# A change to a kernel

A Trainium2 kernel in raw Bass. Each change is traced through the code before it is run; then its result is given, and at the end why.

## The inputs

From the reference program:

~~~python
D_MODEL = 2048
BATCH = 1
SEQ = 256
DEPTH = 2
CTX_LEN = 256
GRID_W = 64
D_MIX = D_MODEL
HEAD_DIM = 128
ATTN_W = D_MIX // 2
N_HEADS = ATTN_W // HEAD_DIM
N_KV_HEADS = 2
GQA_GROUP = N_HEADS // N_KV_HEADS
KV_W = N_KV_HEADS * HEAD_DIM
POOL_W = D_MIX // 4
POOL_WINDOWS = (2, 4, 8, 16)
POOL_GROUPS = len(POOL_WINDOWS)
POOL_GC = POOL_W // POOL_GROUPS
FOURIER_W = D_MIX - ATTN_W - POOL_W
FOURIER_GROUPS = 4
FOURIER_GC = FOURIER_W // FOURIER_GROUPS
OFF_Q = 0
OFF_K = OFF_Q + ATTN_W
OFF_V = OFF_K + KV_W
OFF_POOL = OFF_V + KV_W
OFF_FOURIER = OFF_POOL + POOL_W
OFF_GATE = OFF_FOURIER + FOURIER_W
IN_W = OFF_GATE + D_MIX
Q_BLOCK = 128
ROPE_THETA = 10000.0
AXIS_ROT = HEAD_DIM // 2
EPS = 1e-6
CHUNK = 64
N_EVEN = (DEPTH + 1) // 2
N_ODD = DEPTH // 2
ROPE_THETA_2 = 500000.0
NORM_EPS = 1e-5
A_HEADS = 8
A_HEAD_DIM = 128
A_ROPE_DIM = A_HEAD_DIM // 4
A_NOPE_DIM = A_HEAD_DIM - A_ROPE_DIM
A_V_DIM = 128
A_WIDTH = A_HEADS * A_V_DIM
A_Q_RANK = 512
A_KV_RANK = 256
def setup_inputs(seed=0):
    out = dict(first_inputs(seed))
    for name, value in second_inputs(seed + 1).items():
        if name != "x":
            out[name + "_2"] = value
    return out
def setup_inputs(seed=0):
    import zlib
    import numpy as np
    out = dict(_drawn_inputs(seed))
    spreads = {}
    factors = {'ctx': 2.764,
     'ada_b': 3.637,
     'norm_g': 4.535,
     'q_norm_g': 8.0,
     'k_norm_g': 8.0,
     'pool_scale': 6.022,
     'norm_xattn_2': 8.0,
     'norm_mem_2': 8.0,
     'final_norm_2': 8.079,
     'dsa_cq_norm_2': 3.866,
     'dsa_ckv_norm_2': 8.0,
     'dsa_kidx_norm_2': 3.577,
     'rwkv_w2_2': 3.572,
     'rwkv_a0_2': 3.548,
     'rwkv_k_k_2': 8.0,
     'rwkv_k_a_2': 6.28,
     'rwkv_ln_w_2': 6.966,
     'rwkv_ln_b_2': 7.308,
     's5_lam_re_2': 64.0,
     's5_lam_im_2': 22.056,
     's5_log_dt_2': 25.08,
     's5_b_re_2': 30.808,
     's5_b_im_2': 31.312,
     's5_c_re_2': 30.896,
     's5_c_im_2': 30.944,
     's5_b_glu_2': 39.678,
     'norm_ffn_2': 4.637}
    for name, (base, spread) in spreads.items():
        noise = np.random.default_rng([zlib.crc32(name.encode()), seed]).standard_normal(out[name].shape)
        drawn = base * np.exp(spread * noise) if base else spread * noise
        out[name] = jnp.asarray(drawn.astype(out[name].dtype))
    for name, factor in factors.items():
        out[name] = (out[name] * factor).astype(out[name].dtype)
    return out
~~~

## The kernel

This version passes the check below. Parts that the changes do not touch are left out, as marked.

~~~python
import numpy as np
import concourse.bass as bass
from concourse import mybir
from contextlib import ExitStack
F = mybir.dt.float32
FR = mybir.dt.float32r
I32 = mybir.dt.int32
ACT = mybir.ActivationFunctionType
ALU = mybir.AluOpType
AX = mybir.AxisListType
P = 128
RING = 3
# ... lines 13 to 17 left out
        self.sem, self.n, self.at = sem, 0, {}
    def up(self, key=None, by=1):
        self.n += by
        if key is not None:
            self.at[key] = self.n
        return self.sem, by
    def of(self, key):
        return self.sem, self.at.get(key, 1)
# ... lines 26 to 29 left out
        self.do, self.met = do, {}
    def wait_ge(self, sem, value):
        if value > self.met.get(sem.name, 0):
            self.met[sem.name] = value
            self.do.wait_ge(sem, value)
class Count:
    def matmul(self, *a, **k):
        return self
# ... lines 38 to 40 left out
class Banks:
    def __init__(self, banks):
        self.banks, self.i, self.free = banks, 0, [None] * len(banks)
    def take(self, sig, key):
        j = self.i % len(self.banks)
        self.i += 1
        was, self.free[j] = self.free[j], (sig, key)
        return self.banks[j], (was[0].of(was[1]) if was else (sig.sem, 0))
    def part(self, a, b):
        p = Banks(self.banks[a:b])
        p.free = self.free[a:b]
        return p
# ... lines 53 to 58 left out
def r3(ap, k):
    return ap.rearrange("p (k t) -> p k t", k=k)
class K:
    def __init__(self, nc, ctx, D, at, cat):
# ... lines 63 to 66 left out
        self.act, self.dve, self.gps = sem("act_result"), sem("dve_result"), sem("pool_result")
# ... lines 68 to 73 left out
        self.ps = [ctx.enter_context(nc.psum_tensor(f"ps{i}", [P, 512], F)) for i in range(8)]
# ... lines 75 to 92 left out
        self.sq = [self.scr[:, 1024:2048], self.scr[:, 3072:4096]]
# ... lines 94 to 96 left out
        self.at, self.cat = at, cat
# ... lines 98 to 111 left out
        self.bank = {}
# ... lines 113 to 116 left out
        self.slabs, self.piece, self.raw, self.first, self.out_by = [], [], {}, {}, []
# ... lines 118 to 268 left out
def pe_tile(K, p, op, opkey, freed, side=None, every=4, order=None):
# ... lines 270 to 316 left out
def act_part(K, op, opkey, k, src):
    K.a.do.activation(part(op, 0, k, src), src, ACT.Copy).then_inc(*K.act.up((*opkey, k)))
def dve_part(K, op, opkey, k, src):
    K.v.wait_ge(*K.act.of((*opkey, k)))
    K.v.do.tensor_tensor(part(op, 1, k, src), src, part(op, 0, k, src).bitcast(F), ALU.subtract).then_inc(*K.dve.up((*opkey, k)))
def pe_norm(K, key, kt):
    pe = K.pe
    b, was = K.xb.take(K.act, (*key, "std"))
    K.bank[key] = b
    pe.wait_ge(*was)
    for k in range(kt):
        pe.wait_ge(*(K.dve if k % 2 else K.act).of((*key, "sq", k)))
        t = pe.do.matmul(b[:, 0:256], K.ones, K.sq[k // 4 % 2][:, k % 4 * 256:k % 4 * 256 + 256], start=k == 0, stop=k == kt - 1)
        if k % 4 == 3 or k == kt - 1:
            t.then_inc(*K.prod.up((*key, "sq", k // 4)))
def act_norm_sum(K, key, src, kt, D, eps):
    a = K.a
    for k in range(0, kt, 2):
        if k >= 8:
            a.wait_ge(*K.prod.of((*key, "sq", k // 4 - 2)))
        a.do.activation(K.sq[k // 4 % 2][:, k % 4 * 256:k % 4 * 256 + 256], src(k), ACT.Square).then_inc(*K.act.up((*key, "sq", k)))
    a.wait_ge(*K.prod.of((*key, "sq", (kt - 1) // 4)))
    a.do.activation(K.rstd, K.bank[key][:, 0:256], ACT.Sqrt, bias=K.eps[eps], scale=1.0 / D).then_inc(*K.act.up((*key, "std")))
def dve_norm_sum(K, key, src, kt):
    v = K.v
    for k in range(1, kt, 2):
        if k >= 8:
            v.wait_ge(*K.prod.of((*key, "sq", k // 4 - 2)))
        v.do.tensor_tensor(K.sq[k // 4 % 2][:, k % 4 * 256:k % 4 * 256 + 256], src(k), src(k), ALU.mult).then_inc(*K.dve.up((*key, "sq", k)))
# ... lines 346 to 362 left out
def dve_shifted(K, op, opkey, k, y, shift):
    K.v.wait_ge(*K.act.of((*opkey, k)))
    K.v.do.scalar_tensor_tensor(out=half(op, 1, k), in0=y, scalar=shift(k), in1=half(op, 0, k).bitcast(F), op0=ALU.add,
                                op1=ALU.subtract).then_inc(*K.dve.up((*opkey, k)))
# ... lines 367 to 370 left out
        v.do.scalar_tensor_tensor(out=dst(k), in0=src(k), scalar=gain(k), in1=K.rstd, op0=ALU.mult,
                                  op1=ALU.mult).then_inc(*K.dve.up((*key, "y", k)))
def adder(K, key):
    return K.gps if key in (("nf", 0), ("nf", 1)) else K.dve
def act_square(K, key, k, src, z=0, gain=1.0):
# ... lines 376 to 378 left out
    a.do.activation(K.sqr[z][k % 2] if k else K.acc[z], src, ACT.Square, scale=gain).then_inc(*K.act.up((*key, "sq", k)))
def dve_square(K, key, k, z=0):
    v = K.v
    if k:
        v.wait_ge(*K.act.of((*key, "sq", k)))
# ... lines 384 to 386 left out
def pool_square(K, key, k):
    g = K.g
    g.wait_ge(*K.act.of((*key, "sq", k)))
    if k > 1:
        g.wait_ge(*K.gps.of((*key, "acc", k - 1)))
    g.do.tensor_tensor(K.acc[0], K.acc[0], K.sqr[0][k % 2], ALU.add).then_inc(*K.gps.up((*key, "acc", k)))
def pe_total(K, key, z=0):
    pe = K.pe
    b, was = K.xb.take(K.act, (*key, "std"))
    K.bank[key] = b
# ... lines 397 to 410 left out
    K.a.do.activation(half(op, 0, k), src, ACT.Identity, scale=gain).then_inc(*K.act.up((*opkey, k)))
def dve_scaled(K, op, opkey, k, src, gain):
    K.v.wait_ge(*K.act.of((*opkey, k)))
    K.v.do.scalar_tensor_tensor(out=half(op, 1, k), in0=src, scalar=gain, in1=half(op, 0, k).bitcast(F), op0=ALU.mult,
                                op1=ALU.subtract).then_inc(*K.dve.up((*opkey, k)))
# ... lines 416 to 445 left out
def act_turn(K, h, n, qt):
# ... lines 447 to 450 left out
    a.do.activation(h.pt(n)[:, 0:j, qt * P:(qt + 1) * P], r3(K.bank[h.key("pt", n, qt)][:, 0:h.nk], j),
                    ACT.Copy).then_inc(*K.act.up(h.key("ptc", n, qt)))
# ... lines 453 to 463 left out
def dve_max(K, h, n, qt, mask=None):
# ... lines 465 to 478 left out
def act_exp(K, h, n, qt, masked=False):
# ... lines 480 to 487 left out
    a.do.activation(h.p(n, qt), x, ACT.Exp, bias=st[:, 1:2], scale=SC, accum_out=st[:, 2:3]).then_inc(*K.act.up(h.key("ex", n, qt)))
# ... lines 489 to 498 left out
    K.X = r3(K.place("x1", K.low, 8192), 16)
    K.M = r3(K.place("m", o, 4096), 16)
    K.cst = K.place("const1", o + 4096, 1920)
    o += 4096 + 1920
    con = lambda n: K.cst[:, K.cat[n][0]:K.cat[n][0] + K.cat[n][1]]
    K.cos1, K.sin1, K.perm1, K.csc = con("cos1"), con("sin1"), con("perm1"), con("csc")
    K.cn, K.snneg = r3(con("cn"), 2), r3(con("snneg"), 2)
    ada = K.place("ada", o + 4736, 304)
    K.ada = [ada[:, 96 * i:96 * i + 96].rearrange("p (k s) -> p k s", s=2) for i in range(2)]
    K.sil = ada[:, 0:16]
    K.gsc = ada[:, 192:224].rearrange("p (k s) -> p k s", s=2)
    K.sc, K.sel = ada[:, 224:286], ada[:, 288:290]
    K.fgn = K.sil
    K.KT = r3(K.place("kt", o, 1024), 2)
    K.VT = K.place("vt", o + 1024, 1024).rearrange("p (t d) -> p t d", t=4)
    z = K.place("z", o + 2048, 1920)
    K.qb = [z[:, 256 * i:256 * i + 256] for i in range(3)]
    K.zb = [z[:, 640 * i:640 * i + 640] for i in range(3)]
    K.fw = K.place("fw", o + 3968, 512)
    K.r2 = K.place("r2", o + 4480, 256)
    scr = K.scr
    K.tq = scr[:, 0:256]
    K.tsq = [scr[:, 256:512], scr[:, 512:768]]
    K.row = scr[:, 768:1024]
    K.fb = [scr[:, 1024 + 256 * i:1280 + 256 * i] for i in range(4)]
    K.sg = [scr[:, 3072:3328], scr[:, 3328:3584]]
    K.ub = [scr[:, 2048 + 512 * i:2560 + 512 * i] for i in range(4)]
    K.vb = [scr[:, 1024:1280], scr[:, 1280:1536]]
# ... lines 527 to 570 left out
    K.bank[key] = b
# ... lines 572 to 592 left out
        K.turning = None
# ... lines 594 to 597 left out
        K.turning = K.fills[K.fill[p]]
def before(l, c):
    return (l, c - 1) if c else (0, 23) if l else None
def act_row(K, l, c):
# ... lines 602 to 605 left out
    a.do.activation(K.row, K.bank["ada", l, c][:, 0:256], ACT.Copy).then_inc(*K.act.up(("row", l, c)))
# ... lines 607 to 633 left out
def act_norm1_parts(K, l, s):
# ... lines 635 to 639 left out
    for k in range(16):
        a.wait_ge(*K.dve.of(("n1", l, s, "y", k)))
        a.do.activation(half(K.opa, 0, k), K.M[:, k, :], ACT.Identity, bias=sh(k)).then_inc(*K.act.up(("h", l, s, k)))
# ... lines 643 to 657 left out
        v.do.scalar_tensor_tensor(out=K.M[:, k, :], in0=x_at(K, s)(k), scalar=K.gsc[:, k, s:s + 1], in1=K.rstd, op0=ALU.mult,
                                  op1=ALU.mult).then_inc(*K.dve.up(("n1", l, s, "y", k)))
# ... lines 660 to 779 left out
def act_gates(K, l, s):
    a, p = K.a, K.first["gate", l, s]
    act_feed(K, p)
    for n in range(16):
# ... lines 784 to 787 left out
        a.do.activation(K.sg[n % 2], K.M[:, n, :], ACT.Sigmoid).then_inc(*K.act.up(("gate", l, s, n)))
# ... lines 789 to 800 left out
def act_small(K, what, l, s, n):
# ... lines 802 to 806 left out
    a.do.activation(u[:, 0:w], K.bank[(what + "1", *t)][:, 0:w], ACT.Copy).then_inc(*K.act.up((what + "1", *t)))
# ... lines 808 to 812 left out
    a.do.activation(K.fb[2 + n % 2], K.bank[(what + "2", *t)][:, 0:256], ACT.Copy).then_inc(*K.act.up((what + "2", *t)))
def dve_gates(K, l, s):
    v, p = K.v, K.first["gate", l, s]
    dve_feed(K, p)
    for n in range(16):
        dve_feed(K, ahead(K, p + n))
        dve_sum(K, p + n, K.M[:, n, :]).then_inc(*K.dve.up(("gsum", l, s, n)))
        v.wait_ge(*K.act.of(("gate", l, s, n)))
        v.do.tensor_tensor(K.M[:, n, :], K.M[:, n, :], K.sg[n % 2], ALU.mult).then_inc(*K.dve.up(("gate", l, s, n)))
# ... lines 822 to 837 left out
def dve_small(K, what, l, s, n):
# ... lines 839 to 842 left out
    if what == "pool":
        v.do.scalar_tensor_tensor(out=m, in0=b, scalar=K.col(f"ps{l}", n), in1=m, op0=ALU.mult, op1=ALU.mult).then_inc(*K.dve.up(("pool3", *t)))
# ... lines 845 to 877 left out
    v.do.scalar_tensor_tensor(out=buf, in0=buf, scalar=gain, in1=K.r2, op0=ALU.mult, op1=ALU.mult).then_inc(*K.dve.up(("hnorm", *t, n)))
def dve_rotate(K, t, n, buf):
# ... lines 880 to 885 left out
    v.do.tensor_tensor(buf, buf, K.tq, ALU.add).then_inc(*K.dve.up(("rot", *t, n)))
# ... lines 887 to 940 left out
def act_vturn(K, l, s, n):
    K.a.wait_ge(*K.prod.of(("vv", l, s, n)))
    K.a.do.activation(K.VT[:, 2 * s:2 * s + 2, P * n:P * n + P], r3(K.bank["vv", l, s, n][:, 0:256], 2),
                      ACT.Copy).then_inc(*K.act.up(("vv", l, s, n)))
# ... lines 945 to 996 left out
def pe_heads(K, l, s, h, i):
# ... lines 998 to 1008 left out
    if 0 <= i - 3 < 8:
        n = i - 3
        for qt in range(2):
# ... lines 1012 to 1014 left out
            pe.wait_ge(*K.dve.of((("hnorm" if s else "rot"), *t, n)))
# ... lines 1016 to 1049 left out
def dve_queries(K, l, s):
    v, t, h = K.v, ("q", l, s), heads1(K, l, s)
    for i in range(13):
# ... lines 1053 to 1058 left out
        for k in mix_ready(l, i) if i > 10 else []:
            dve_part(K, K.opa, ("mix", l, s), k, K.M[:, k, :])
        if 0 <= i - 5 < 8:
            n = i - 5
            v.wait_ge(*K.prod.of(h.key("pv", n)))
            v.do.tensor_tensor(K.M[:, n, :], K.bank[h.key("pv", n)][:, 0:256], K.M[:, n, :], ALU.mult).then_inc(*K.dve.up(h.key("out", n)))
        if 0 <= i - 3 < 8:
            for qt in range(2):
                dve_max(K, h, i - 3, qt)
            for k in mix_ready(l, i):
                dve_part(K, K.opa, ("mix", l, s), k, K.M[:, k, :])
# ... lines 1070 to 1092 left out
def act_wout(K, l, s):
# ... lines 1094 to 1096 left out
    else:
        a.wait_ge(*K.dve.of(("att", l, s, "out", 7)))
        a.do.activation(K.sqr[0][0], K.M[:, 0, :], ACT.Copy).then_inc(*K.act.up("mix0"))
        for k in range(15, -1, -1):
# ... lines 1101 to 1104 left out
            act_part(K, K.opb, ("mix", l, s), k, K.M[:, k, :] if k else K.sqr[0][0])
# ... lines 1106 to 1110 left out
def dve_wout(K, l, s):
    v, p = K.v, K.first["wout", l, s]
    v.wait_ge(*K.dve.of(("att", l, s, "out", 7)))
    if l == 0:
        dve_part(K, K.opa, ("mix", l, s), 7, K.M[:, 7, :])
    else:
        for k in range(15, -1, -1):
            dve_part(K, K.opb, ("mix", l, s), k, K.M[:, k, :] if k else K.sqr[0][0])
# ... lines 1119 to 1121 left out
    elif l:
# ... lines 1123 to 1142 left out
        K.turning = (0, c)
# ... lines 1144 to 1193 left out
def places2(K):
    K.x = r3(K.place("x2", K.low, 4096), 16)
    K.mixw = K.place("mix", K.low + 4096, 4096)
    K.mix = r3(K.mixw, 16)
    o = K.rest
    K.opb = K.place("opb", o, 8192, FR)
    ev = K.place("even", o, 8960)
    K.R, K.KK, K.VV = (r3(ev[:, 2048 * i:2048 * i + 2048], 8) for i in range(3))
    K.LO = r3(ev[:, 6144:6912], 3)
    K.cq, K.ckv, K.kid, K.kro = r3(ev[:, 6912:7936], 4), r3(ev[:, 7936:8448], 2), ev[:, 8448:8704], ev[:, 8704:8960]
    K.spare = ev[:, 6912:8960]
    K.rr, K.omu = K.scr[:, 3072:3328], K.scr[:, 3328:3355]
    K.ht = [K.scr[:, 0:256], K.scr[:, 256:512]]
    q = 12288
    d = K.place("dsa", q + 8192, 7168)
    K.wk = d[:, 0:1024]
    K.ckvT = r3(d[:, 3072:3584], 2)
    K.q8, K.qi = r3(d[:, 1024:3072], 8), r3(d[:, 3584:5632], 8)
    K.SC, K.NEG = r3(d[:, 5632:6144], 2), r3(d[:, 6144:6656], 2)
    K.rot = [d[:, 6656 + 256 * i:6912 + 256 * i] for i in range(2)]
    dc, e = K.mixw[:, 2048:2820], K.scr
    K.dc, K.tab = dc, K.mixw[:, 2820:3844].rearrange("p (a b t) -> p a b t", a=2, b=2)
    K.permA, K.permI, K.inv, K.allow = dc[:, 0:P], dc[:, P:256], dc[:, 256:260], r3(dc[:, 260:772], 2)
    K.an, K.turns, K.iota = (e[:, 512 + 256 * i:768 + 256 * i] for i in range(3))
    K.sqd, K.rsd = [e[:, 1280 + 256 * i:1536 + 256 * i] for i in range(4)], [e[:, 2304 + 256 * i:2560 + 256 * i] for i in range(3)]
    K.sfi, K.wix = e[:, 3360:3362], r3(e[:, 3392:3424], 2)
    w = K.place("rwkv", q, 16384)
    i0 = K.piece[K.first["mixout", 0]][4]
    K.lent = {i0: ("kkn", 3), i0 + 1: ("oc", 3), i0 + 2: ("oc", 3)}
    lora, ra, rb = (K.ring[:, i % RING, :] for i in K.lent)
    eight = lambda a, k: r3(a[:, 512 * k:512 * k + 512], 8)
    K.lwA, K.aaA, K.kkA = ([eight(w, 4 * a + n) for n in range(4)] for a in range(3))
    K.by_chunk = [w[:, 2048 * a:2048 * a + 2048].rearrange("p (n i t) -> p i n t", n=4, i=8) for a in range(3)]
    K.L, K.Wi = w[:, 6144:6656], eight(w[:, 6656:7168], 0)
    K.Wp = w[:, 7168:7688].rearrange("p (i t) -> p i t", i=8)
    u = w[:, 8192:16384]
    K.LW = r3(lora[:, 0:3072], 3)
    K.A, K.RW = ([eight(u[:, a:a + 1024], d) for a in (7168, 0, 1024)] for d in range(2))
    K.BR, K.KA, K.KR = ([eight(u[:, a:a + 1536], d) for a in (2048, 5632)] for d in range(3))
    K.gg = [eight(u, 7 + n) for n in range(4)]
    K.gg_by = u[:, 3584:5632].rearrange("p (n i t) -> p i n t", n=4, i=8)
    K.VTc, K.BTc, K.KTc = ([eight(ra, 2 * a + d) for d in range(2)] for a in range(3))
    K.cmask = ra[:, 3584:4096]
    K.S, K.Ss, K.Rb, K.Ub = [eight(rb, d) for d in range(2)], eight(rb, 2), eight(rb, 3), eight(rb, 4)
    K.Pd, K.Qd, K.X0, K.X1, K.Tt, K.Px, K.oc, K.osq = (eight(K.scr, d) for d in range(8))
    K.rkb, K.T = ([eight(K.spare, 2 * d + a) for d in range(2)] for a in range(2))
    K.kksq = r3(w[:, 6144:8192], 8)
    K.rc = rc = K.place("rwkc", o + 8960, 1920)
    m = lambda d: rc[:, 64 * d:64 * d + 64]
    K.mU, K.mUi, K.u16, K.l16, K.l32, K.l64, K.i64 = (m(d) for d in range(7))
    K.b64, K.ind, K.spread = rc[:, 448:576], rc[:, 576:832].rearrange("p (i h) -> p i h", i=8), rc[0:32, 832:1856]
# ... lines 1245 to 1257 left out
    u5 = K.place("s5u", o, 11056)
    K.U = r3(u5[:, 0:4096], 16)
    K.row5 = [u5[:, 8192 + 1024 * i:9216 + 1024 * i] for i in range(2)]
    K.BT5 = K.row5
    e = u5[:, 10240:11056]
    K.ph5, K.r45, K.lre5, K.lim5, K.fr5, K.fi5 = (e[:, 64 * i:64 * i + 64] for i in range(6))
    K.half5, K.io5 = [e[:, 384:386], e[:, 386:388]], e[:, 456:712]
    f = K.place("s5", q, 16384)
    rot = lambda a, x, n, w: [a[:, x + w * i:x + w * i + w] for i in range(n)]
    z = (K.first["odin"] + 14) % 2 * 4096
    K.TC, K.TB = [K.mixw, f[:, 4096 - z:8192 - z]], [u5[:, 4096:8192], f[:, z:z + 4096]]
    K.an5 = rot(u5, 8192, 2, 512)
    K.K5, K.aq, K.at5 = K.scr[:, 0:1536], K.scr[:, 1536:2048], K.scr[:, 2048:2560]
    K.sq5, K.wv5 = rot(K.scr, 2560, 2, 256), rot(K.scr, 3072, 2, 512)
# ... lines 1272 to 1279 stand in the diff
def pe_evin(K):
    for n in range(35):
        side = None if n else pe_totals(K, ("nf",), ("nm", 0))
        pe_tile(K, K.first["evin"] + n, K.opa, ("nm", 0, "h"), (K.dve, ("evs", n)), side, 6)
        pe_dsa_ahead(K, n)
def shifted(K, n):
    m = 32 if n == 34 else P
    d = (K.R, K.KK, K.VV)[n // 8 - 1][:, n % 8, :] if n < 32 else K.LO[0:m, n - 32, :]
    mu = K.col("mu", n - 8) if n < 32 else K.col("mul", n - 32)
    return d, K.ht[n % 2][0:m], mu[0:m], K.omu[0:m, n - 8:n - 7]
# ... lines 1290 to 1358 left out
def pe_dsa_ahead(K, n):
    pe = K.pe
    if n in (9, 11, 13):
# ... lines 1362 to 1366 left out
        pe.wait_ge(*K.act.of((key, "sq")))
# ... lines 1368 to 1387 left out
def act_dsa_ahead(K, n):
# ... lines 1389 to 1394 left out
    if n in (8, 10, 12):
        key, src, _, _ = dsa_norms(K)[(n - 8) // 2]
        a.wait_ge(*K.dve.of(("evn", {8: 3, 10: 5, 12: 6}[n])))
        for k, x in enumerate(src):
            a.do.activation(K.sqd[k], x, ACT.Square).then_inc(*K.act.up((key, "sq")))
    if n == 20:
        a.wait_ge(*K.load["dsac"].of("dsac"))
        a.wait_ge(*K.prod.of("wix"))
        a.do.activation(K.wix, r3(K.bank["wix"][:, 0:256], 2)[:, :, 32:48], ACT.Copy, scale=1.0 / 32).then_inc(*K.act.up("wix"))
        a.do.activation(K.kro, K.kro, ACT.Copy, scale=K.inv[:, 2:3]).then_inc(*K.act.up("kro"))
    if n in (23, 28):
        i = (n - 23) // 5
        a.wait_ge(*K.dve.of(("angle", i)))
        a.do.activation(dsa_tables(K)[2 * i + 1], K.an, ACT.Sin).then_inc(*K.act.up())
        a.do.activation(K.turns, K.an, ACT.Sin, scale=0.5).then_inc(*K.act.up(("sine", i)))
def dve_dsa_ahead(K, n):
    v, an, y, tab = K.v, K.an, K.turns, dsa_tables(K)
# ... lines 1412 to 1427 left out
    for i in range(2):
        m = n - 19 - 5 * i
        if m == 0:
            v.wait_ge(*K.dve.now())
            v.do.tensor_scalar(an, K.iota, K.sfi[:, 1:2], K.inv[:, i:i + 1], ALU.add, ALU.mult).then_inc(*K.dve.up())
            v.wait_ge(*K.dve.now())
            v.do.tensor_scalar(y, an, float(1 / (2 * np.pi)), MAG, ALU.mult, ALU.add).then_inc(*K.dve.up())
# ... lines 1435 to 1437 left out
        if m in (1, 2):
            for cc in ((C1,), (C2, C3))[m - 1]:
                v.wait_ge(*K.dve.now())
                v.do.scalar_tensor_tensor(out=an, in0=y, scalar=-cc, in1=an, op0=ALU.mult, op1=ALU.add).then_inc(*K.dve.up())
        if m == 3:
            v.wait_ge(*K.dve.now())
            v.do.tensor_scalar(an, an, 3.1415925, -3.1415925, ALU.min, ALU.max).then_inc(*K.dve.up(("angle", i)))
# ... lines 1445 to 1450 left out
    if n in (32, 33):
# ... lines 1452 to 1454 left out
        v.do.tensor_tensor(an, K.bank[key][:, 0:256], sin, ALU.mult).then_inc(*K.dve.up((*key, "sin")))
        v.do.tensor_tensor(buf, buf, cos, ALU.mult).then_inc(*K.dve.up())
        v.wait_ge(*K.dve.now())
        v.do.tensor_tensor(buf, buf, an, ALU.add).then_inc(*K.dve.up((*key, "done")))
def rotated(K):
    return K.rot
# ... lines 1461 to 1599 left out
def act_dsa(K):
# ... lines 1601 to 1603 left out
    a.do.activation(K.ckvT.rearrange("p a b -> p (a b)"), K.bank["ckvT"][:, 0:512], ACT.Copy).then_inc(*K.act.up("ckvT"))
    for n in range(11):
        if n < 8:
            a.wait_ge(*K.prod.of(done_of("qidx", n)))
            a.do.activation(K.qi[:, n, :], K.bank["qidx", n][:, 0:256], ACT.Copy).then_inc(*K.act.up(("qidx", n)))
# ... lines 1609 to 1618 left out
    for n in range(8):
        a.wait_ge(*K.prod.of(done_of("uq", n)))
        a.do.activation(K.q8[:, n, :], K.bank["uq", n][:, 0:256], ACT.Copy).then_inc(*K.act.up(("uq", n)))
# ... lines 1622 to 1624 left out
    for i in range(13):
        if i < 8:
# ... lines 1627 to 1631 left out
            a.do.activation(ql(K, i), K.bank["lat", i][:, 0:512], ACT.Copy).then_inc(*K.act.up(("lat", i)))
# ... lines 1633 to 1638 left out
        if 0 <= i - 3 < 8:
# ... lines 1640 to 1643 left out
            a.do.activation(olat(K, n), K.bank[h.key("pv", n)][:, 0:512], ACT.Copy).then_inc(*K.act.up(("ol", n)))
# ... lines 1645 to 1681 left out
def dve_select(K):
    v = K.v
    def of(qt):
        return K.SC[:, qt, :], K.m8[:, qt, :], *(K.scr[:, 1536 + 1024 * qt + 256 * i:1792 + 1024 * qt + 256 * i] for i in range(4))
    def at(key, qt):
# ... lines 1687 to 1751 left out
def pe_bank(K, banks, key, freed):
    b, was = banks.take(*freed)
    K.bank[key] = b
    K.pe.wait_ge(*was)
    return b
# ... lines 1757 to 1774 left out
def pe_columns(K):
# ... lines 1776 to 1778 left out
    for j in range(4):
        bs = [pe_bank(K, K.wide, ("p" + name, j), (K.act, (name, 2 * j + 1))) for name in ("lw", "aa")]
# ... lines 1781 to 1823 left out
def act_columns(K):
# ... lines 1825 to 1831 left out
    for j in range(4):
        a.wait_ge(*K.prod.of(("pgg", j)))
        for i in range(2):
            a.do.activation(K.gg_by[:, 2 * j + i, :, :], r3(K.bank["pgg", j][:, 256 * i:256 * i + 256], 4),
                            ACT.Copy).then_inc(*K.act.up(("gg", j)))
# ... lines 1837 to 1861 left out
def act_prepare(K, n):
# ... lines 1863 to 1880 left out
    for i in range(8):
        a.do.activation(K.rkb[n % 2][:, i, :], chunk_of(K.R, n)[:, i, :], ACT.Copy, scale=K.col("r_k", i)).then_inc(*K.act.up(("Rr", n)))
# ... lines 1883 to 1929 left out
def act_turned(K, n):
    a = K.a
    for name, dst in (("VT", K.VTc), (None, None), ("BT", K.BTc), ("KT", K.KTc)):
        yield
        if name:
            a.wait_ge(*K.prod.of(("p" + name, n)))
            a.do.activation(dst[n % 2], bank8(K, ("p" + name, n)), ACT.Copy).then_inc(*K.act.up((name, n)))
# ... lines 1937 to 2005 left out
def act_inverse(K, n):
# ... lines 2007 to 2010 left out
    a.do.activation(K.Pd, bank8(K, ("P2", n)), ACT.Copy).then_inc(*K.act.up(("Pd", n, 1)))
    a.do.activation(K.Qd, bank8(K, ("Q2", n)), ACT.Copy).then_inc(*K.act.up(("Qd", n, 1)))
    yield
    a.wait_ge(*K.prod.of(("P4", n)))
    a.do.activation(K.Qd, bank8(K, ("Q4", n)), ACT.Copy).then_inc(*K.act.up(("Qd", n, 2)))
    a.do.activation(K.Pd, bank8(K, ("P4", n)), ACT.Copy).then_inc(*K.act.up(("Pd", n, 2)))
    yield
    a.wait_ge(*K.prod.of(("P4T", n)))
    a.do.activation(K.Qd, bank8(K, ("Q8", n)), ACT.Copy).then_inc(*K.act.up(("Qd", n, 3)))
    yield
    yield
    for j in range(2):
        a.wait_ge(*K.prod.of(("pTt", n, j)))
        a.do.activation(K.Tt, bank8(K, ("pTt", n, j)), ACT.Copy).then_inc(*K.act.up(("Tt", n, j)))
        a.wait_ge(*K.prod.of(("pPx", n, j)))
        a.do.activation(K.Px, bank8(K, ("pPx", n, j)), ACT.Copy).then_inc(*K.act.up(("Px", n, j)))
# ... lines 2027 to 2060 left out
def pe_chunk(K, n):
# ... lines 2062 to 2087 left out
    pe_by_head_onto(K, K.bank["po", n], K.BR[d], K.Ub, last=True).then_inc(*K.prod.up(("po", n)))
    yield
def act_chunk(K, n):
    a = K.a
    for name, dst in (("Rb", K.Rb), ("Ub", K.Ub)):
        a.wait_ge(*K.prod.of(("p" + name, n)))
        a.do.activation(dst, bank8(K, ("p" + name, n)), ACT.Copy).then_inc(*K.act.up((name, n)))
# ... lines 2095 to 2127 left out
def dve_finish(K, n):
# ... lines 2129 to 2134 left out
    v.do.tensor_tensor(oc, bank8(K, ("po", n)), along(K.omean), ALU.subtract).then_inc(*K.dve.up(("oc", n)))
# ... lines 2136 to 2333 left out
def act_xvturn(K, l, n):
    K.a.wait_ge(*K.prod.of(("xv", l, n)))
    K.a.do.activation(K.VX[:, :, P * n:P * n + P], r3(K.bank["xv", l, n][:, 0:256], 2), ACT.Copy).then_inc(*K.act.up(("xv", l, n)))
# ... lines 2337 to 2472 left out
def act_s5_columns(K):
# ... lines 2474 to 2487 left out
    a.do.activation(K.lamT, K.bank["lamT"][0:64, 0:256], ACT.Copy).then_inc(*K.act.up("lamT"))
def dve_s5_columns(K):
# ... lines 2490 to 2549 left out
    tt(fi, fi, x, ALU.subtract)
    tt(fi, fi, ph2, ALU.mult, "fi")
def dve_s5_table(K, j):
# ... lines 2553 to 2560 left out
    if which == "c":
        over = lambda a: a[:, :, None].broadcast_to([P, 64, 16])
        a, b = (over(K.lre5), over(K.lim5)) if j else (over(K.fr5), over(K.fi5))
# ... lines 2564 to 2574 left out
    for c in range(2):
        v.do.tensor_tensor(dst[c], src[c], a, ALU.mult).then_inc(*K.dve.up())
        yield
        for h in range(2):
            s = slice(g // 2 * h, g // 2 * h + g // 2)
# ... lines 2580 to 2582 left out
            v.do.tensor_tensor(dst[c][:, s], dst[c][:, s], T, ALU.add if c else ALU.subtract).then_inc(*K.dve.up(("table", j)))
            yield
def act_s5_pads(K, j):
# ... lines 2586 to 2589 left out
    for u in range(4 * j, 4 * j + 4):
# ... lines 2591 to 2594 left out
        for q in range(2):
# ... lines 2596 to 2601 left out
            a.do.activation(o, i, ACT.Copy, scale=K.half5[which == "b"][:, q:q + 1]).then_inc(*K.act.up(("pad", u)))
# ... lines 2603 to 2619 left out
def pool_s5_rows_back(K):
# ... lines 2621 to 2623 left out
    for c in range(2):
        for r in range(4):
            for q in range(2):
                at = 32 * r + 16 * q
                rows = K.D["s5lam"].rearrange("(m r) (c q t) -> r c q m t", r=4, c=2, q=2)[r, c, q]
                g.do.dma_start(K.row5[c][at:at + 16, :].rearrange("p (m t) -> p m t", m=16),
                               rows[None].broadcast_to([16, 16, 64])).then_inc(*K.load["row5"].up("row5", 16))
# ... lines 2631 to 2682 left out
def pool_odin(K):
    g, p = K.g, K.first["odin"]
# ... lines 2685 to 2700 left out
    for rt in K.rt5:
        g.do.memset(r3(rt, 4)[:, :, 0:1], 0.0).then_inc(*K.gps.up("zeros"))
    pool_s5_angle(K, 1)
    pool_feed(K, p + 15)
def sp_s5_tables(K):
    sp, p = K.sp, K.first["odin"]
# ... lines 2707 to 2711 left out
    sp.wait_ge(*K.prod.of(("z5", 3)))
    load_b(K, sp, 2)
    sp.wait_ge(*K.prod.of(("y5", 3)))
    load_c(K, sp, 2)
    sp.wait_ge(*K.prod.of(("z5", 7)))
    load_b(K, sp, 3)
    sp.wait_ge(*K.prod.of(("y5", 7)))
    load_c(K, sp, 3)
ORDER_K = {0: 2, 3: 3, 6: 1, 9: 0}
def pe_odin(K):
    for n in range(16):
        side = None if n else pe_totals(K, ("nm", 1))
        pe_tile(K, K.first["odin"] + n, K.opa, ("nm", 1, "h"), (K.dve, ("us", n)), side, 6)
# ... lines 2725 to 2733 stand in the diff
    pe = K.pe
    b, was = K.xb.take(K.act, ("K", s))
    K.bank["K", s] = b
    pe.wait_ge(*was)
    pe.wait_ge(*K.load["kc"].of(("kc", s)))
    pe.wait_ge(*K.act.of(("bt", s)))
    C = K.TC[0].rearrange("p (k j c i) -> p k j c i", k=4, j=16, c=2)
    B = K.BT5[s % 2].rearrange("p (c j i) -> p c j i", c=2, j=16)
    for m in range(4):
        for c in range(2):
            for q in range(4):
                t = pe.do.matmul(b[32 * q:32 * q + 32, 96 * m:96 * m + 96], B[:, c, 4 * m + q, :], C[:, 0:3, 4 * m + q, c, :],
                                 start=c == 0, stop=c == 1)
    t.then_inc(*K.prod.up(("K", s)))
def act_odin(K):
    a, p = K.a, K.first["odin"]
    for n in range(16):
# ... lines 2751 to 2753 left out
        if n in ORDER_K:
            s = ORDER_K[n]
            a.wait_ge(*K.load["bt%d" % (s % 2)].of(("bt", s)))
            a.do.activation(K.BT5[s % 2][:, 512:1024], K.BT5[s % 2][:, 512:1024], ACT.Copy, scale=-1.0).then_inc(*K.act.up(("bt", s)))
        if n - 1 in ORDER_K:
            s = ORDER_K[n - 1]
            a.wait_ge(*K.prod.of(("K", s)))
            a.do.activation(K.K5[:, 384 * s:384 * s + 384], K.bank["K", s][:, 0:384], ACT.Copy).then_inc(*K.act.up(("K", s)))
# ... lines 2762 to 2765 left out
def dve_odin(K):
    v, p, steps = K.v, K.first["odin"], dve_s5(K)
# ... lines 2768 to 2778 left out
def pool_s5_angle(K, m):
# ... lines 2780 to 2783 left out
    else:
        g.wait_ge(*K.gps.of(("angle5", m - 1)))
    four = in_fours(K.io5)[:, :, 0][:, None, None, :].broadcast_to([P, 2, 4, 64])
    turn = of_step(K.ph5, 2 * m, 2)[:, :, :, None].broadcast_to([P, 2, 4, 64])
    g.do.tensor_tensor(K.aq.rearrange("p (d m k) -> p d m k", d=2, m=4), four, turn, ALU.mult).then_inc(*K.gps.up(("turn5", m)))
    g.wait_ge(*K.act.of(("whole5", m)))
    g.do.tensor_scalar(K.at5, K.at5, -MAG, None, ALU.add).then_inc(*K.gps.up())
    g.wait_ge(*K.gps.now())
    if m >= 2:
        g.wait_ge(*K.act.of(("tab", 2 * m - 3)))
    g.do.tensor_tensor(K.an5[m % 2], K.aq, K.at5, ALU.subtract).then_inc(*K.gps.up(("angle5", m)))
def act_s5_whole(K, m):
# ... lines 2796 to 2808 stand in the diff
    a.do.activation(sq, sq, ACT.Square).then_inc(*K.act.up())
    if n >= 3:
        a.wait_ge(*K.dve.of(("w", n - 3)))
    a.do.activation(r3(rt, 4)[:, :, 1:64], of_step(K.r45, n)[:, 0, :, None].broadcast_to([P, 4, 63]), ACT.Copy).then_inc(*K.act.up())
    a.wait_ge(*K.act.now())
# ... lines 2814 to 2820 stand in the diff
        pe_s5_out(K, s, 0)
        if s < 2:
            pe_s5_in(K, s + 2)
        pe_s5_out(K, s, 1)
def pe_s5_in(K, s):
# ... lines 2826 to 2832 stand in the diff
            for c in range(2):
                for q in range(4):
                    q0 = 32 * q
                    t = pe.do.matmul(bs[q][:, 256 * c + 64 * m:256 * c + 64 * m + 64], B[q0:q0 + 32, 3 - r, m, c, :],
                                     K.U[q0:q0 + 32, 4 * s + m, 64 * r:64 * r + 64], start=r + m + c == 0, stop=r + m + c == 7)
# ... lines 2838 to 2913 stand in the diff
        if n in (10, 14):
            dve_s5_out(K, n - 8)
            dve_s5_out(K, n - 7)
        yield
    for i in range(10, 16):
        dve_s5_out(K, i)
def dve_s5_out(K, i):
    v = K.v
    v.wait_ge(*K.prod.of(("y5", i // 2 * 2 + 1)))
    v.do.scalar_tensor_tensor(out=K.U[:, i, :], in0=K.U[:, i, :], scalar=K.col("sd", i),
                              in1=K.bank["y5", i // 4, i // 2 % 2][:, 256 * (i % 2):256 * (i % 2) + 256],
                              op0=ALU.mult, op1=ALU.add).then_inc(*K.dve.up(("u5", i)))
def pool_s5(K):
    g = K.g
    slab_split(K, g, K.first["odin"] + 15)
# ... lines 2929 to 2938 stand in the diff
def pe_glu(K):
    for n in range(16):
        pe_tile(K, K.first["glu"] + n, K.opa, ("gl",), (K.dve, ("gls", n)))
def act_glu(K):
    a, p = K.a, K.first["glu"]
    a.wait_ge(*K.prod.of(("y5", 15)))
    a.wait_ge(*K.dve.of(("u5", 15)))
    act_feed(K, p)
    a.wait_ge(*K.act.now())
# ... lines 2948 to 2953 left out
def dve_glu(K):
    v, p = K.v, K.first["glu"]
    v.wait_ge(*K.prod.of(("y5", 15)))
# ... lines 2957 to 2969 left out
def dve_last(K):
# ... lines 2971 to 2974 left out
    for i in range(4):
        s = slice(4 * i, 4 * i + 4)
        v.do.tensor_tensor(K.mix[:, s, :], K.mix[:, s, :], K.rstd[:, None, :].broadcast_to([P, 4, 256]),
# ... lines 2978 to 3024 left out
def pool_program(K):
# ... lines 3026 to 3037 left out
    g.wait_ge(*K.prod.of(("y5", 15)))
# ... lines 3039 to 3046 left out
def program(nc, D, out, at, cat):
    with ExitStack() as ctx:
        k = K(nc, ctx, D, at, cat)
# ... lines 3050 to 3103 left out
def host_arrays(inp):
# ... lines 3105 to 3112 left out
    for l in L:
        cols += [(f"ada_b{l}", col(inp["ada_b"][l])), (f"norm_g{l}", col(inp["norm_g"][l])),
                 (f"qg{l}", col(inp["q_norm_g"][l])), (f"kg{l}", col(inp["k_norm_g"][l])),
                 (f"ps{l}", col(inp["pool_scale"][l]))]
    cols += [("fg", col(inp["final_norm_g"]))]
    host_arrays2(inp, o, cols)
    at, n = {}, 0
    for k, v in cols:
        at[k] = (n, v.shape[1])
# ... lines 3122 to 3133 left out
    return o, at, cat
def host_consts2():
    c = {}
    n = np.arange(256)
    c["iota"] = np.broadcast_to(n.astype(np.float32), (P, 256))
    th = np.float32(500000.0)
    def inv(rot):
        return (th ** (-np.arange(0, rot, 2, dtype=np.float32) / np.float32(rot))).astype(np.float32)
# ... lines 3142 to 3238 left out
def kernel(**inputs):
# ... lines 3240 to 3243 left out
    arrays, at, cat = host_arrays({n: _np.asarray(v) for n, v in inputs.items()})
# ... lines 3245 to 3254 left out
~~~

## The check

Each version is built for the chip and then run in the instruction-level simulator with its race detector on. The run must end, and the outputs must be finite and agree with the reference within bounds. A version can fail by a data race, a semaphore race, a deadlock, NaN or inf, wrong values, a read of memory that it has not written, or a refusal by the build. The simulator fills memory that was never written with NaN and refuses most reads of bytes that still belong to an earlier tile.

## Change 1, to the kernel above

~~~diff
--- before.py
+++ after.py
@@ -1272,8 +1272,8 @@
     i0 = K.piece[K.first["glu"]][4]
     K.lent5 = (i0 + 1, i0 + 2)
     ra, rb = (K.ring[:, i % RING, :] for i in K.lent5)
-    K.cs5, K.rt5 = rot(ra, 0, 3, 768), rot(ra, 2304, 3, 256)
-    K.m5 = [ra[:, 3072:4096], u5[:, 9216:10240]]
+    K.cs5, K.rt5 = rot(ra, 0, 3, 768) + [u5[:, 9216:9984]], rot(ra, 2304, 3, 256)
+    K.m5 = [ra[:, 3072:3584], ra[:, 3584:4096]]
     K.p5 = rot(rb, 0, 4, 1024) + rot(f, 8192, 4, 1024)
 def xb(K, i):
     return K.x[:, i, :]
@@ -2725,9 +2725,8 @@
         if n in ORDER_K:
             pe_s5_direct(K, ORDER_K[n])
         if n == 12:
-            at = K.ps.index(K.bank["tile", K.first["odin"] + 10])
-            K.z5b = Banks([K.ps[i] for i in (3, 4, 5, 6, 7, at)])
-            K.y5b = Banks([K.ps[i] for i in range(3) if i != at])
+            last = [K.bank["tile", K.first["odin"] + n] for n in (10, 11, 12)]
+            K.z5b, K.y5b = Banks(K.ps[3:8] + last[0:2]), Banks(last[2:3])
             K.pe.wait_ge(*K.act.of(("K", 0)))
             pe_s5_in(K, 0)
 def pe_s5_direct(K, s):
@@ -2796,13 +2795,13 @@
     K.a.wait_ge(*K.gps.of(("turn5", m)))
     K.a.do.activation(K.at5, K.aq, ACT.Copy, scale=1.0, bias=MAG).then_inc(*K.act.up(("whole5", m)))
 def act_s5_tables(K, n):
-    a, an, sq, c, rt = K.a, K.an5[n // 2 % 2][:, 256 * (n % 2):256 * (n % 2) + 256], K.sq5[n % 2], K.cs5[n % 3], K.rt5[n % 3]
+    a, an, sq, c, rt = K.a, K.an5[n // 2 % 2][:, 256 * (n % 2):256 * (n % 2) + 256], K.sq5[n % 2], K.cs5[n % 4], K.rt5[n % 3]
     a.wait_ge(*K.gps.of(("angle5", n // 2)))
     if n < 3:
         a.wait_ge(*K.gps.of("zeros"))
-    else:
-        a.wait_ge(*K.dve.of(("p", n - 3)))
-        a.wait_ge(*K.gps.of(("p", n - 3)))
+    elif n >= 4:
+        a.wait_ge(*K.dve.of(("p", n - 4)))
+        a.wait_ge(*K.gps.of(("p", n - 4)))
     a.do.activation(c[:, 256:512], an, ACT.Sin, scale=-6.283185).then_inc(*K.act.up())
     a.do.activation(sq, an, ACT.Sin, scale=3.1415925).then_inc(*K.act.up())
     a.wait_ge(*K.act.now())
@@ -2814,7 +2813,7 @@
     a.do.activation(c[:, 0:256], sq, ACT.Copy, scale=-2.0, bias=1.0).then_inc(*K.act.up())
     a.do.activation(c[:, 512:768], sq, ACT.Copy, scale=2.0, bias=-1.0).then_inc(*K.act.up(("tab", n)))
 def pe_s5(K):
-    K.pe.wait_ge(*K.dve.of(("u", 13)))
+    K.pe.wait_ge(*K.dve.of(("u", 14)))
     pe_s5_in(K, 1)
     K.pe.wait_ge(*K.dve.of(("u", 15)))
     for s in range(4):
@@ -2826,7 +2825,9 @@
     pe = K.pe
     pe.wait_ge(*K.load[LOADED_B[s]].of(("tb", s)))
     pe.wait_ge(*K.dve.of(("u", 4 * s + 3)))
-    bs = [pe_bank(K, K.z5b, ("z5", 4 * s + q), (K.dve, ("m1", 4 * s + q))) for q in range(4)]
+    bs = [pe_bank(K, K.z5b, ("z5", 4 * s + q), (K.dve, ("p", 4 * s + q))) for q in range(4)]
+    if s:
+        pe.wait_ge(*K.act.of(("w", 4 * s - 4)))
     B = K.TB[s % 2].rearrange("p (k m c t) -> p k m c t", k=4, m=4, c=2)
     for r in range(4):
         for m in range(4):
@@ -2838,76 +2839,83 @@
     t.then_inc(*K.prod.up(("z5", 4 * s + 3)))
 def pe_s5_out(K, s, h):
     pe = K.pe
-    b = pe_bank(K, K.y5b, ("y5", s, h), (K.dve, ("u5", 4 * s + 2 * h + 1)))
+    b = pe_bank(K, K.z5b if (s, h) == (3, 1) else K.y5b, ("y5", s, h), (K.dve, ("u5", 4 * s + 2 * h + 1)))
     pe.wait_ge(*K.act.of(("K", 0)))
     if s:
         pe.wait_ge(*K.load["tc%d" % (s % 2)].of(("tc", s)))
-    pe.wait_ge(*K.dve.of(("x", 4 * s + 3)))
+    pe.wait_ge(*K.dve.of(("p", 4 * s + 3)))
     pe.wait_ge(*K.gps.of(("x", 4 * s + 3)))
     C = K.TC[s % 2].rearrange("p (k j c i) -> p k j c i", k=4, j=16, c=2)
     direct = K.K5.rearrange("p (m k i) -> p m k i", m=16, k=3)
     for m in (2 * h, 2 * h + 1):
         y = b[:, 256 * (m % 2):256 * (m % 2) + 256]
-        for z in range(2):
+        for z in range(3):
             for q in range(4):
-                pe.do.matmul(y[32 * q:32 * q + 32, 192:256], C[:, 0, 4 * m + q, z, :],
-                             K.p5[4 * s % 8 + q][:, 512 * z + 64 * m:512 * z + 64 * m + 64], start=z == 0, stop=z == 1)
+                pe.do.matmul(y[32 * q:32 * q + 32, 192:256], C[:, 0, 4 * m + q, z // 2, :],
+                             K.p5[4 * s % 8 + q][:, 256 * z + 64 * m:256 * z + 64 * m + 64], start=z == 0, stop=z == 2)
         for k in range(3):
             for q in range(4):
                 q0 = 32 * q
                 pe.do.matmul(y[q0:q0 + 32, 64 * k:192], direct[q0:q0 + 32, 4 * s + m, k, :], K.U[q0:q0 + 32, 4 * s + m, 0:192 - 64 * k],
                              start=k == 0, stop=False)
         for r in range(3):
-            for z in range(2):
+            for z in range(3):
                 for q in range(4):
-                    t = pe.do.matmul(y[32 * q:32 * q + 32, 64 * r + 1:64 * r + 64], C[:, r + 1, 4 * m + q, z, :],
-                                     K.p5[4 * s % 8 + q][:, 512 * z + 64 * m:512 * z + 64 * m + 63], start=False, stop=r == 2 and z == 1)
+                    t = pe.do.matmul(y[32 * q:32 * q + 32, 64 * r + 1:64 * r + 64], C[:, r + 1, 4 * m + q, z // 2, :],
+                                     K.p5[4 * s % 8 + q][:, 256 * z + 64 * m:256 * z + 64 * m + 63], start=False, stop=r == 2 and z == 2)
     t.then_inc(*K.prod.up(("y5", 4 * s + 2 * h + 1)))
 def act_s5(K):
     a = K.a
     for n in range(3, 16):
         if n % 2 == 0:
             act_s5_whole(K, n // 2)
+        act_s5_rows(K, n - 3)
         act_s5_tables(K, n)
+    for n in (13, 14, 15):
+        act_s5_rows(K, n)
     for i in range(16):
         a.wait_ge(*K.dve.of(("u5", i)))
         a.do.activation(K.U[:, i, :], K.U[:, i, :], ACT.Gelu_apprx_tanh).then_inc(*K.act.up(("gelu", i)))
+def act_s5_rows(K, n):
+    K.a.wait_ge(*K.dve.of(("p", n)))
+    if n >= 2:
+        K.a.wait_ge(*K.gps.of(("p", n - 2)))
+    K.a.do.activation(K.wv5[n % 2], K.bank["z5", n][:, 0:512], ACT.Copy).then_inc(*K.act.up(("w", n)))
 def slab_split(K, e, p):
     e.wait_ge(*K.hi.of((p, 1)))
     e.wait_ge(*K.lo.of(p))
     e.wait_ge(*K.lo2.of(p))
 def dve_s5(K):
     v = K.v
-    for n in range(17):
+    for n in range(18):
+        m = n - 1
         if n < 16:
-            c, b, M = K.cs5[n % 3], K.bank["z5", n][:, 0:512], K.m5[n % 2]
+            c, b, M = K.cs5[n % 4], K.bank["z5", n][:, 0:512], K.m5[n % 2]
+            over = lambda a: a[:, None, :].broadcast_to([P, 2, 256])
             v.wait_ge(*K.prod.of(("z5", n // 4 * 4 + 3)))
             v.wait_ge(*K.act.of(("tab", n)))
-            v.do.tensor_tensor(M[:, 512:1024], b, c[:, 256:768], ALU.mult).then_inc(*K.dve.up(("m2", n)))
-            v.do.tensor_tensor(M[:, 0:512], b, c[:, 0:512], ALU.mult).then_inc(*K.dve.up(("m1", n)))
-        yield
-        m = n - 1
+            v.do.tensor_tensor(r3(M, 2), r3(b, 2), over(c[:, 256:512]), ALU.mult).then_inc(*K.dve.up(("m2", n)))
+        if n < 16:
+            v.wait_ge(*K.dve.of(("m2", n)))
+            v.do.tensor_tensor(r3(b, 2), r3(b, 2), over(c[:, 0:256]), ALU.mult).then_inc(*K.dve.up(("m1", n)))
+        yield
         if 0 <= m < 16:
-            wv, rt, M = K.wv5[m % 2], K.rt5[m % 3], K.m5[m % 2]
-            v.wait_ge(*K.dve.of(("zz", m)))
-            if m >= 2:
-                v.wait_ge(*K.gps.of(("p", m - 2)))
+            w, rt = K.bank["z5", m][:, 0:512], K.rt5[m % 3]
             for o in range(2):
-                v.do.tensor_tensor_scan(wv[:, 256 * o:256 * o + 256], rt, M[:, 512 * o:512 * o + 256], 0.0, ALU.mult, ALU.add).then_inc(*K.dve.up(("w", m)))
+                h = slice(256 * o, 256 * o + 256)
+                v.wait_ge(*K.dve.of(("zz", m, o)))
+                v.do.tensor_tensor_scan(w[:, h], rt, w[:, h], 0.0, ALU.mult, ALU.add).then_inc(*K.dve.up(("w", m)))
         if n < 16:
-            M = K.m5[n % 2].rearrange("p (o h t) -> p o h t", o=2, h=2)
             v.wait_ge(*K.dve.of(("m1", n)))
-            v.do.tensor_tensor(M[:, :, 0], M[:, :, 0], M[:, :, 1], ALU.subtract).then_inc(*K.dve.up(("zz", n)))
+            v.do.tensor_tensor(b[:, 0:256], b[:, 0:256], M[:, 256:512], ALU.subtract).then_inc(*K.dve.up(("zz", n, 0)))
+            v.do.tensor_tensor(b[:, 256:512], b[:, 256:512], M[:, 0:256], ALU.add).then_inc(*K.dve.up(("zz", n, 1)))
         if 0 <= m < 16:
             v.wait_ge(*K.dve.of(("w", m)))
             if m == 0:
                 slab_split(K, v, K.first["odin"] + 15)
             if m >= 8:
                 v.wait_ge(*K.prod.of(("y5", m // 4 * 4 - 5)))
-            v.do.tensor_tensor(K.p5[m % 8][:, 0:512], wv, K.cs5[m % 3][:, 0:512], ALU.mult).then_inc(*K.dve.up(("p", m)))
-            x = K.p5[m % 8]
-            v.wait_ge(*K.dve.of(("p", m)))
-            v.do.tensor_tensor(x[:, 0:256], x[:, 0:256], x[:, 256:512], ALU.add).then_inc(*K.dve.up(("x", m)))
+            v.do.tensor_tensor(K.p5[m % 8][:, 0:512], w, K.cs5[m % 4][:, 0:512], ALU.mult).then_inc(*K.dve.up(("p", m)))
         if n in (7, 11, 15):
             dve_s5_out(K, n - 7)
             dve_s5_out(K, n - 6)
@@ -2929,10 +2937,10 @@
     for n in range(16):
         if n % 2 and (n + 3) // 2 < 8:
             pool_s5_angle(K, (n + 3) // 2)
-        g.wait_ge(*K.dve.of(("w", n)))
+        g.wait_ge(*K.act.of(("w", n)))
         if n >= 8:
             g.wait_ge(*K.prod.of(("y5", n // 4 * 4 - 5)))
-        g.do.tensor_tensor(K.p5[n % 8][:, 512:1024], K.wv5[n % 2], K.cs5[n % 3][:, 256:768], ALU.mult).then_inc(*K.gps.up(("p", n)))
+        g.do.tensor_tensor(K.p5[n % 8][:, 512:1024], K.wv5[n % 2], K.cs5[n % 4][:, 256:768], ALU.mult).then_inc(*K.gps.up(("p", n)))
         x = K.p5[n % 8]
         g.wait_ge(*K.gps.of(("p", n)))
         g.do.tensor_tensor(x[:, 512:768], x[:, 512:768], x[:, 768:1024], ALU.add).then_inc(*K.gps.up(("x", n)))
~~~

### Trace

1. Hunks in order.
- `cs5` goes from three slots to four, the fourth `u5[:, 9216:9984]`. `m5` becomes two 512-wide halves of `ra[:, 3072:4096]`.
- `z5b` gets seven PSUM banks (`ps[3:8]` and the banks of odin tiles 10 and 11). `y5b` gets one (tile 12's).
- `act_s5_tables`: index `n % 4`, waits on `("p", n - 4)`.
- `pe_s5`: the wait moves from `u` 13 to `u` 14.
- `pe_s5_in`: banks are freed by dve `p`, with an added wait on act `w`.
- `pe_s5_out`: three products per output, and `(3, 1)` takes a `z5b` bank.
- New `act_s5_rows` copies the PSUM bank to `wv5`.
- `dve_s5`: multiply, combine and scan run in place in PSUM. DVE's `x` is gone and there are 18 trips.
- `pool_s5`: waits on act `w`, reads `cs5[n % 4]`.

2. Space. `cs5[0..2]` use `ra` 0 to 2304, `rt5` 2304 to 3072, and `m5` 3072 to 3584 and 3584 to 4096, so nothing overlaps. `cs5[3]` lies in `BT5[1]` (9216 to 10240), below `e` at 10240 and above `an5`, which ends at 9216. `BT5[1]` serves s=3 (n=3) and s=1 (n=6). ACT runs `a.wait_ge(*K.prod.of(("K", s)))` at n=7, after PE has read s=1. ACT itself then writes `cs5[3]` in `act_s5_tables(3)`, so that wait orders it.

3. Arithmetic. The table is c = [cos, S, -cos]. The old code formed re·cos - im·S and re·S + im·cos. New: M = [re·S, im·S], b = [re·cos, im·cos]. Then `b[:, 0:256] - M[:, 256:512]` and `b[:, 256:512] + M[:, 0:256]` give the same two rows. DVE's `p` is [w0·cos, w1·S], no longer summed. PE adds z=0 and z=1 with `C[..., z // 2, :]` = plane 0. z=2 reads offset 512, Pool's sum w0·S - w1·cos, with plane 1. The values match, and start and stop fall on z=0 and z=2.

4. Operands. Each DVE instruction has at most one PSUM tensor input: b with c, b with M, `rt` with w, w with `cs5`. PSUM writes are fp32. Pool's product reads only `wv5` and `cs5`, both in SBUF, as required of an engine without PSUM access. The broadcast shapes [P, 2, 256] match `r3(M, 2)` and `r3(b, 2)`.

5. DVE order in a trip. `m1` overwrites b that `m2` reads, and `v.wait_ge(*K.dve.of(("m2", n)))` stands between. `zz` waits `m1`, a later count than `m2`. The scan of m waits `("zz", m, o)`, and `p` waits `("w", m)`. At trip 2, can `m2` overwrite `m5[0]` while `zz` 0 still reads it? Trip 1's scan waited for both `zz` 0 increments. Trip 16 does only m=15; trip 17 has n=17, m=16 and issues nothing. The yield count per trip is unchanged.

6. Table reuse. Table 4 overwrites `cs5[0]`, read by m2, m1 and p on DVE and by Pool's p; the waits are dve `p` 0 and gps `p` 0. Table 3 is the first use of slot 3 and needs neither. `rt5[n % 3]` still waits dve `w` n-3, the scan's key. Pool waits act `w` n, which ACT issues after `tab` n, so the table is written. `wv5[n % 2]` is rewritten after gps `p` n-2.

7. Bank reuse in `z5b`, by take number modulo 7. s=0 takes slots 0 to 3; s=1 takes 4, 5, 6, 0. Slots 5 and 6 are the banks of tiles 10 and 11. The old code waited `u` 13 for tile 10's bank, which fits tiles rotating over three banks, so 13 and 14 land there. `wait u 14` covers both. The rotation's own lines are left out. Slot 0 held z5 0: dve `p` 0 and act `w` 0 are waited.
- s=2 takes 1 to 4, which held z5 1 to 4. Does ACT still read z5 4? The wait is act `w` 4.
- s=3 takes 5, 6, 0, 1, which held z5 5 to 8; waits `p` 5 to 8 and `w` 8.
- `(3, 1)` is take 16, slot 2, which held z5 9. It waits `p` 9; ACT's read is covered by `K.gps.of(("x", 15))`, since Pool's p 15 waits act `w` 15.

8. Do DVE and ACT meet in one bank? `act_s5_rows(n)` waits dve `p` n, DVE's last access to bank n, and PE refills only after act `w`. The rule that two engines must not share a bank × quadrant holds. The bits are unaffected by DVE writes, as the Trainium skill's PSUM page states; `start=r + m + c == 0` clears the whole bank, so later slices overwrite DVE's leftovers.

9. Single `y5b` bank, a deadlock question. It is tile 15's bank, and `u` 15 is waited before the first output.
- `out(0,0)` needs p 3 and x 3. `in(2)` needs p 4 and w 4, from DVE trip 5.
- `out(0,1)` needs `u5` 1, issued at the end of trip 7, which needs only y5 1. Trip 8 needs z5 11, from `in(2)`, already queued ahead of `out(0,1)`. Trip 9's p 8 needs y5 3, now available.
- `out(1,0)` needs `u5` 3, end of trip 10. `in(3)` needs p 8 and w 8. Trip 11 ends with `u5` 5 on y5 5; trip 12 needs z5 15. `out(1,1)` needs `u5` 5. Trip 13's p 12 needs y5 7.
- `out(2,0)` needs `u5` 7, end of trip 14; trip 15 needs y5 9. `out(2,1)` needs `u5` 9, end of trip 15. Trip 16 gives p 15. `out(3,0)` needs `u5` 11 and p 15, both reached in the tail. `(3,1)` needs no `u5`. The chain closes.

10. ACT against Pool. ACT n=4 issues whole5 2, then rows 1, then table 4. Pool at n=1 waits whole5 2 before its p 1, and rows 1 does not wait for Pool. Middle: at Pool n=7 angle 5 needs whole5 5 at ACT n=10. ACT n=9 needs gps p 4 (rows 6) and p 5 (table 9), both already issued by Pool. Last: Pool n=11 asks whole5 7 at ACT n=14; ACT n=13 needs gps p 8 and p 9, behind y5 3 and keys that ACT raises by n=12. DVE trip 3 needs tab 3, which follows rows 0 on p 0, from trip 1. No cycle.

11. Start of `in(1)`: PE waits act `w` 0, ACT reaches rows 0 after `act_odin`, and that waits p 0, which needs z5 3 and the slab waits. PE has already issued tile 15, so nothing here waits on a later PE instruction.

12. After the loop. `glu` reuses tile banks now held by z5 12 and 13. `act_glu` waits y5 15 and `u5` 15, after all `act_s5_rows`, before feeding the operand. `p5` rewrites at m=8 still wait y5 3. The printed waits of `sp_s5_tables` use only z5 and y5 keys. Whether a left-out line still uses dve `x` or the old `zz` key is not visible.

13. Weighing. No fault was found. The riskiest access is PE refilling z5 banks that ACT now reads late; `pe.wait_ge(*K.act.of(("w", 4 * s - 4)))` closes it, exactly to the last reused bank. The remaining risk is the unseen tile rotation. The forecast is a pass.

Verdict before the run: it passes the check (chance of passing: 84 in 100).

### Result

The version passed the check. It also gave the right result on a Trainium2 chip.

## Why change 1 passed

A near version failed with a data race:

~~~text
PsumBankConflict: PSUM bank conflict (core 0): DVE READ(ps3) and the earlier Activation READ(ps3) both use PSUM bank 3, partitions 0-31, and nothing orders them: the earlier instruction is Activation instruction #1911 and engine DVE is only synchronized with Activation instructions through #1904.
Prior Instruction I-28752 : ACT Activation wait:S[dve_result]>=2240 out=[dt.float32@scr_55_set+3072:[[4096, 128], [1, 512]]] in=[dt.float32@ps3_set:[[512, 128], [1, 512]], 0, 1, 0] func=ActivationFunctionType.Copy  update:S[act_result]++1
[cut]
~~~

From that version to this one:

~~~diff
--- before.py
+++ after.py
@@ -2878,5 +2878,5 @@
         a.do.activation(K.U[:, i, :], K.U[:, i, :], ACT.Gelu_apprx_tanh).then_inc(*K.act.up(("gelu", i)))
 def act_s5_rows(K, n):
-    K.a.wait_ge(*K.dve.of(("w", n)))
+    K.a.wait_ge(*K.dve.of(("p", n)))
     if n >= 2:
         K.a.wait_ge(*K.gps.of(("p", n - 2)))
~~~

The easiest place to break is `act_s5_rows`. ACT copies bank `z5` n to `K.wv5[n % 2]` for Pool, and DVE's product `w` times `K.cs5[m % 4][:, 0:512]` reads the same bank. Both are reads, yet the Trainium skill's PSUM page says two engines may not be in one bank and quadrant together, reads against reads included; the message applies the same rule.

`K.a.wait_ge(*K.dve.of(("p", n)))` puts ACT's copy after DVE's last use of that bank. The near version waited on `("w", n)`, the scan, so the copy and the product were unordered. Its message names DVE READ(ps3) against Activation #1911, with output at `scr_55_set+3072`, which is `wv5[0]`, so n is even. `ps3` is slot 0 of `z5b` and holds `z5` 0, 7 and 14, so the copy is row 0 or 14. The DVE read is likely the `p` product of the same row.

PE's refill is held by the frees on `("p", 4 * s + q)` and by `K.act.of(("w", 4 * s - 4))`. The last reused rows are 0, 4 and 8 for s = 1, 2 and 3, which is exactly 4 * s - 4. The near version on a chip: not run.

The trace in hindsight. The forecast was right. Step 8 decided it: `act_s5_rows(n)` waits DVE `p` n, the one line in which the near version differs. Step 13 ranked PE's refill as riskier; the near run shows the ACT and DVE pair breaking, which step 8 had closed. Recounted: seven slots, (3, 1) as take 16 on slot 2 after `z5` 9, and `y5b` freed by `u5` 1, 3, 5, 7, 9 and 11. 

Step 7 inferred the tile rotation from the old `u` 13 wait, and step 9's "tile 15's bank" rests on the same guess. Step 12 left open unseen uses of the dropped keys. The clean run settles these for the checker.

To carry over. When a change makes a second engine read a PSUM bank that DVE works on in place, check that its wait names DVE's last access, reads included, and not just the write that made the data. Then check that PE's refill waits for both readers.
